# A change to a kernel

A Trainium2 kernel in Tile. Each change is traced through the code before it is run; then its result is given, and at the end why.

## The inputs

From the reference program:

~~~python
D_MODEL = 1024
BATCH = 1
SEQ = 256
DEPTH = 2
GRID_W = 64
CTX_LEN = 256
N_MIXERS = 2
HEAD_DIM = 64
N_HEADS = D_MODEL // HEAD_DIM
DECAY_LORA = 64
AAA_LORA = 64
GATE_LORA = 128
CONV_W = 3
N_EXPERTS = 16
N_GROUPS = 4
EXPERTS_PER_GROUP = N_EXPERTS // N_GROUPS
TOP_K = 2
EXPERT_DIM = 512
N_RWKV = (DEPTH + N_MIXERS - 1) // N_MIXERS
N_SCONV = DEPTH // N_MIXERS
RMS_EPS = 1e-6
GN_EPS = 64e-5
L2_EPS = 1e-12
kernel_name = 'hybrid_rwkv7_shortconv_grouped_moe_prefix_dit'
_drawn_inputs = setup_inputs
def setup_inputs(seed: int = 0) -> dict:
    key = jax.random.key(seed)
    ks = iter(jax.random.split(key, 48))
    def nrm(shape, scale):
        return scale * jax.random.normal(next(ks), shape, jnp.float32)
    def uni(shape, lo, hi):
        return jax.random.uniform(next(ks), shape, jnp.float32, lo, hi)
    d, na, nb = D_MODEL, N_RWKV, N_SCONV
    inv = d ** -0.5
    return {
        'x': nrm((BATCH, SEQ, d), 1.0),
        'c': nrm((BATCH, d), 1.0),
        'ctx': nrm((BATCH, CTX_LEN, d), 1.0),
        'c_ctx': nrm((d,), 1.0),
        'ada_w': nrm((DEPTH, d, 6 * d), 0.5 * inv),
        'ada_b': nrm((DEPTH, 6 * d), 0.01),
        'norm_g': 1.0 + nrm((DEPTH, 2, d), 0.02),
        'rw_mu': uni((na, 6, d), 0.0, 1.0),
        'rw_w_rkv': nrm((na, 3, d, d), inv),
        'rw_w0': uni((na, 2, d), -6.0, -1.0),
        'rw_w1': nrm((na, 2, d, DECAY_LORA), inv),
        'rw_w2': nrm((na, 2, DECAY_LORA, d), 0.1 * DECAY_LORA ** -0.5),
        'rw_a0': nrm((na, 2, d), 0.1),
        'rw_a1': nrm((na, 2, d, AAA_LORA), inv),
        'rw_a2': nrm((na, 2, AAA_LORA, d), 0.5 * AAA_LORA ** -0.5),
        'rw_g1': nrm((na, d, GATE_LORA), inv),
        'rw_g2': nrm((na, GATE_LORA, d), GATE_LORA ** -0.5),
        'rw_k_k': 0.85 + nrm((na, d), 0.05),
        'rw_k_a': 1.0 + nrm((na, d), 0.05),
        'rw_r_k': nrm((na, N_HEADS, HEAD_DIM), 0.1),
        'rw_gn_w': 1.0 + nrm((na, d), 0.02),
        'rw_gn_b': nrm((na, d), 0.01),
        'rw_w_o': nrm((na, d, d), inv),
        'sc_w_in': nrm((nb, d, 3 * d), inv),
        'sc_conv': nrm((nb, CONV_W, d), CONV_W ** -0.5),
        'sc_w_out': nrm((nb, d, d), inv),
        'router_w': nrm((d, N_EXPERTS), inv),
        'router_b': nrm((N_EXPERTS,), 0.01),
        'moe_w_gate': nrm((DEPTH, N_EXPERTS, d, EXPERT_DIM), inv),
        'moe_w_up': nrm((DEPTH, N_EXPERTS, d, EXPERT_DIM), inv),
        'moe_w_down': nrm((DEPTH, N_EXPERTS, EXPERT_DIM, d), EXPERT_DIM ** -0.5),
        'final_g': 1.0 + nrm((d,), 0.02),
    }
def setup_inputs(seed=0):
    import zlib
    import numpy as np
    out = dict(_drawn_inputs(seed))
    spreads = {}
    factors = {'rw_w1': 8.0,
     'rw_w2': 4.591,
     'rw_r_k': 3.033,
     'rw_gn_w': 11.347,
     'rw_gn_b': 40.907,
     'final_g': 23.84}
    for name, (base, spread) in spreads.items():
        noise = np.random.default_rng([zlib.crc32(name.encode()), seed]).standard_normal(out[name].shape)
        drawn = base * np.exp(spread * noise) if base else spread * noise
        out[name] = __import__('jax').numpy.asarray(drawn.astype(out[name].dtype))
    for name, factor in factors.items():
        out[name] = (out[name] * factor).astype(out[name].dtype)
    return out
~~~

## The kernel

This version passes the check below. Parts that the changes do not touch are left out, as marked.

~~~python
import itertools
from contextlib import ExitStack
import numpy as np
import concourse.bass as bass
import concourse.tile as tile
from concourse import mybir
F32 = mybir.dt.float32
F32R = mybir.dt.float32r
AF = mybir.ActivationFunctionType
ALU = mybir.AluOpType
AX = mybir.AxisListType
PSUM = bass.MemoryType.PSUM
DRAM = bass.MemoryType.DRAM
D = 1024
T = 256
TC = 256
TT = T + TC
P = 128
# ... lines 19 to 78 left out
_CN = [("ident", 128), ("i2", 64), ("maskb", 128), ("unit", 2), ("maskg", 256), ("maskh", 64),
# ... lines 80 to 86 left out
def _constants():
# ... lines 88 to 90 left out
    def put(name, a):
        a = np.broadcast_to(np.asarray(a, np.float32).reshape(a.shape[0], -1), (P, dict(_CN)[name]))
# ... lines 93 to 98 left out
    put("unit", np.stack([p % 32 < 16, p % 32 >= 16], 1))
# ... lines 100 to 107 left out
    put("iota", np.broadcast_to(p[None], (P, P)))
    put("gidx", np.broadcast_to(4.0 - np.tile(np.arange(4), 2)[None], (P, 8)))
    put("eidx", np.broadcast_to(16.0 - np.tile(np.arange(16), 2)[None], (P, 32)))
    return c
class Kern:
    def __init__(self, tc, nc, io):
        self.tc, self.nc, self.io = tc, nc, io
    def split(self, hi, lo, src):
        self.nc.scalar.copy(hi, src)
# ... lines 117 to 124 left out
    def k(self, name, a=0, b=None):
        w = dict(_CN)[name]
        t, o = (self.cst, 0) if CO[name] < NC1 else (self.cst2, NC1)
        return t[:, CO[name] - o + a:CO[name] - o + (w if b is None else b)]
# ... lines 129 to 134 left out
        ring = self.ring if self.nw % (nb + ne) < nb else self.extra
# ... lines 136 to 138 left out
    def extra_ring(self, es, n, name):
        self.extra = es.enter_context(self.tc.tile_pool(name=name, bufs=n))
# ... lines 141 to 144 left out
    def ada(self, l, cg, into=None, ps=None):
        nc = self.nc
        ws = [self.wpiece(self.io["ada"][l, cg][:, 2048 * hf:2048 * hf + 2048], into and into[hf]) for hf in range(2)]
# ... lines 148 to 158 left out
        nc.vector.tensor_add(self.mod[l][:, cg * 4:cg * 4 + 4, :], t[:, :, 0:2],
                             self.v("ada_b", l * 48 + cg * 4, 4).unsqueeze(2).broadcast_to([P, 4, 2]))
    def adas(self, n):
        for _ in range(n):
            if self.todo:
                for _ in self.ada(*self.todo.pop(0)):
                    pass
                yield
    def rms_spread(self, ps, nt, pool, psum):
# ... lines 168 to 172 left out
        for t in range(nt):
            nc.tensor.transpose(pb[:, t * P:t * P + P], rs[:, 2 * t:2 * t + 1].broadcast_to([P, P]), self.k("ident"))
# ... lines 175 to 181 left out
    def setup(self, es):
        tc, nc, io = self.tc, self.nc, self.io
        self.nw, self.nextra, self.nring = 0, 0, 2
        self.keep = es.enter_context(tc.tile_pool(name="keep", bufs=1))
        self.ring = es.enter_context(tc.tile_pool(name="ring", bufs=2))
        self.small = es.enter_context(tc.tile_pool(name="small", bufs=1))
# ... lines 188 to 201 left out
    def rwkv_proj(self, right):
        tc, nc, io = self.tc, self.nc, self.io
        xsr = right.enter_context(tc.tile_pool(name="p1xr", bufs=1, side="right"))
        wsp = right.enter_context(tc.tile_pool(name="p1ws", bufs=2, side="right"))
        vop = right.enter_context(tc.tile_pool(name="p1vo", bufs=2, side="right"))
        psr = right.enter_context(tc.tile_pool(name="p1pr", bufs=2, side="right", space=PSUM))
        with ExitStack() as es:
            big = es.enter_context(tc.tile_pool(name="p1big", bufs=1))
            xsl = es.enter_context(tc.tile_pool(name="p1xl", bufs=1))
            tmp = es.enter_context(tc.tile_pool(name="p1tmp", bufs=2))
            psl = es.enter_context(tc.tile_pool(name="p1ps", bufs=2, space=PSUM))
            self.extra_ring(es, 2, "p1ring")
            ps2 = es.enter_context(tc.tile_pool(name="p1n", bufs=2, space=PSUM))
# ... lines 215 to 224 left out
                h = wsp.tile([P, *n], F32R, tag="wh", name="wh")
# ... lines 226 to 249 left out
            raw.append(self.wpiece(io["rk"][1, 0][:, 2048:]))
# ... lines 251 to 272 left out
            def columns(half):
                c = slice(4 * half, 4 * half + 4)
                made = []
                for which, (a, b, h, k) in zip((1, 0), cols):
                    i = nc.vector.scalar_tensor_tensor(a[:, c], self.mod[0][:, 8 + 4 * half:12 + 4 * half, which], 1.0,
                                                   self.v("norm_g", 4 * half, 4), op0=ALU.add, op1=ALU.mult)
                    made.append(i)
# ... lines 280 to 296 left out
            def mixing_k(out, fb):
# ... lines 298 to 301 left out
                hi = nc.scalar.copy(out[0][:, fb], x1[:, fb])
                eng = nc.gpsimd if fb % 2 and fb > GP else nc.vector
                return hi, eng.tensor_sub(out[1][:, fb], x1[:, fb], out[0][:, fb].bitcast(F32))
            def behind(instructions):
                es = ExitStack()
                for i in instructions:
                    es.enter_context(tc.issue_after(i.ins))
                return es
            def mixing(which, n, out, where, start=None):
# ... lines 311 to 316 left out
                for fb in range(NB):
# ... lines 318 to 322 left out
                    nc.scalar.copy(out[0][:, fb], t)
# ... lines 324 to 327 left out
            def advance(n):
                for _ in range(n):
                    while todo and next(todo[0], 0) == 0:
                        todo.pop(0)
            def drain(gen):
                for _ in gen:
# ... lines 334 to 337 left out
            def defer(*gens):
# ... lines 339 to 341 left out
                for g in gens:
                    if next(g, 0) != 0:
                        pend.append(g)
# ... lines 345 to 347 left out
            def proj_fm(x, wi, n, done, steps, begun=()):
# ... lines 349 to 354 left out
                for i in range(0, len(begun), 2):
# ... lines 356 to 358 left out
                    ready.append(wsplit(self.wpiece(piece(i // 2 + 2))))
# ... lines 360 to 369 left out
            def k_done(fb, pt):
                kt = tmp.tile([P, TT], F32, tag="ko", name="ko", bufs=3)
                nc.scalar.copy(kt, pt)
# ... lines 373 to 385 left out
                nc.scalar.copy(rx, rn.unsqueeze(2).broadcast_to([P, 8, 64]))
# ... lines 387 to 394 left out
            def r_done(fb, pt):
                rt = tmp.tile([P, TT], F32, tag="ko", name="ro", bufs=3)[:, :T]
                nc.scalar.copy(rt, pt)
# ... lines 398 to 400 left out
            def prepare(which, n, where, start=None):
                mix[which] = []
                g = mixing(which, n, mix[which], where, start)
                todo.append(g)
                return g
            def lora(which, j, n, func, dst):
# ... lines 407 to 418 left out
                for d in range(2):
                    hi, lo = slice(64 * d, 64 * d + 64), slice(64 - 64 * d, 128 - 64 * d)
                    nc.scalar.copy(dst[d][hi], t[hi])
# ... lines 422 to 444 left out
                gate = [i for fb in range(4) for i in mixing_k(mix[1], fb)][-4:]
            if not GW:
                split = [wsplit(raw[0], 2)]
            if GN:
                with behind(i if CI < 2 else gate[:CN]):
                    for fb in range(4, NB):
                        neighbours(fb)
            gate = gate if CI == 2 else [i for fb in range(4) for i in mixing_k(mix[1], fb)][-4:]
            with behind(gate):
                begin(0)
                next(ada[1])
                split.append(wsplit(raw[1]))
                begin(1)
                next(ada[3])
                for fb in range(4, NB):
                    premix(fb)
                    if fb == FA:
                        next(ada[1], 0)
                next(ada[3], 0)
                columns(1)
            late = [i for fb in range(4, NB) for i in mixing_k(mix[1], fb)][-4:]
            gate = late if GA else gate
            g = prepare(3, TT, ("L1", "L0"), modulate)
            proj_fm(mix[1], 1, TT, k_done, 1, begun)
            drain(g)
            drain(self.adas(PH1[0]))
            g = prepare(0, T, ("R0",))
            advance(3)
            lora(3, 0, TT, AF.Tanh, self.tw)
            drain(g)
            drain(self.adas(PH1[1]))
            g = [prepare(5, T, ("R1",)), prepare(4, TT, ("L0", "L1"))]
            proj_fm(mix[0], 0, T, r_done, 2)
            drain(g[0])
            drain(self.adas(PH1[2]))
            lora(5, 2, T, AF.Sigmoid, self.sg)
            drain(g[1])
            drain(self.adas(PH1[3]))
            g = prepare(2, TT, ("R0", "R1"))
            advance(4)
            lora(4, 1, TT, AF.Copy, self.ta)
            drain(g)
            drain(self.adas(PH1[4]))
        def project_v():
            xh, xl = mix[2]
            for half in range(2):
                for q in range(2):
                    wh, wl = wsplit(self.wpiece(io["wv"][half][:, 2048 * q:2048 * q + 2048]), WV)
                    wh = wh.rearrange("p (k m) -> p k m", k=NB)
                    wl = wl.rearrange("p (k m) -> p k m", k=NB)
                    for tt in range(4):
                        pt = psr.tile([P, 512], F32, tag="proj", name="vps")[:, :256]
                        for kc in range(NB):
                            s = slice(tt * P, tt * P + P)
                            self.mm3(pt, (xh[:, kc, s], xl[:, kc, s]), (wh[:, kc], wl[:, kc]),
                                     kc == 0, kc == NB - 1)
                        vt = vop.tile([P, 256], F32, tag="vo", name="vo")
                        nc.vector.tensor_copy(vt, pt)
                        o = half * 512 + q * 256
                        nc.sync.dma_start(self.v_d[tt * P:tt * P + P, o:o + 256], vt)
                        yield
        return project_v()
    def rwkv_wkv(self, project_v, right, h, outer):
        tc, nc, io = self.tc, self.nc, self.io
        with ExitStack() as es:
            kw = dict(reuse_waits="tile")
            early = es.enter_context(ExitStack())
            two = early.enter_context(tc.tile_pool(name="p2two", bufs=2, **kw))
# ... lines 513 to 519 stand in the diff
                    (eng or nc.gpsimd).memset(t, fill)
                return t
            def sets(pool, n):
                return {k: [[static([P, 4, w], f"{k}{n}{d}{w}", None, pool) for w in (64, P)] for d in range(2)]
                        for k in (("rd", "gq", "hk") if n < 2 else ("rd", "hk"))}
            al_bd = static([P, NCH, P], "al_bd")
            be_bd = static([P, 4, P], "be_bd")
            ka_bd = static([P, 4, P], "ka_bd")
            b_bd = [static([P, NCH, P], f"b_bd{d}", eng=nc.vector) for d in range(2)]
            at_bd = [static([P, NCH, P], f"at_bd{d}", None) for d in range(2)]
            maps = [sets(st, 0)]
# ... lines 531 to 537 stand in the diff
            kah = st.tile([P, NB], F32, name="kah")
            kai = st.tile([P, NB], F32, name="kai")
            nc.vector.tensor_scalar_mul(kah, self.v("k_a", 0, 8), 0.5)
            nc.vector.tensor_scalar(kai, kah, -1.0, 1.0, op0=ALU.mult, op1=ALU.add)
            wah = st.tile([P, 32], F32, name="wah")
            nc.vector.tensor_scalar_mul(wah, self.v("w0", 0, 32), 0.5)
            def halves(fn):
                for h in range(2):
                    fn(h, slice(64 * h, 64 * h + 64))
            def c64(t):
                return t.rearrange("p (c t) -> p c t", t=64)
            def pcopy(out, in_):
                nc.gpsimd.tensor_scalar_mul(out, in_, 1.0)
            class Pair:
                pass
            def load(fb):
                q = Pair()
                q.fb = fb
                q.fs = fs = slice(fb * P, fb * P + P)
                q.kt = two.tile([P, TT], F32, tag="kt", name="kt", bufs=1)
                nc.sync.dma_start(q.kt, self.k_d[fb])
                q.kk = two.tile([P, TT], F32, tag="kkh", name="kkh", bufs=1)
                nc.sync.dma_start(q.kk, self.kk_d[fb])
                l2 = two.tile([P, 4 * P], F32, tag="l2", name="l2", bufs=1)
                nc.sync.dma_start(l2, io["lora2"][fb][:, :4 * P])
                q.l2 = [two.tile([P, 4 * P], F32R, tag=f"l2{i}", name=f"l2{i}", bufs=1) for i in range(2)]
                nc.scalar.copy(q.l2[0], l2)
                (nc.vector if fb in L2E else nc.gpsimd).tensor_sub(q.l2[1], l2, q.l2[0].bitcast(F32))
                q.rt = two.tile([P, T], F32, tag="rt", name="rt", bufs=1)
                nc.sync.dma_start(q.rt, self.r_d[fb])
                q.ea = [None] * 2
                q.yg = h[:, fb, :]
                q.b = [b_bd[2 * (fb % 2) + d] for d in range(2)]
                q.at = [at_bd[2 * (fb % 2) + d] for d in range(2)]
                q.rd, q.hk, q.gq = maps[fb % 3]["rd"], maps[fb % 3]["hk"], maps[fb % 2]["gq"]
                return q
            def load_late(q):
                fb, fs = q.fb, q.fs
                q.vt = two2.tile([P, 2, P], F32, tag="vt", name="vt", bufs=2)
                nc.sync.dma_start(q.vt, self.v_d[TC:TT, fs].rearrange("(a p) f -> p a f", p=P))
                q.g2 = two2.tile([P, P], F32, tag="g2", name="g2", bufs=2)
                nc.sync.dma_start(q.g2, io["lora2"][fb][:, 4 * P:])
                q.vbd = v_bd[fb % 2]
                halves(lambda h, hs: nc.sync.dma_start(
                    q.vbd[hs, :, hs], self.v_d[:, fb * P + 64 * h:fb * P + 64 * h + 64]
                    .rearrange("(c s) f -> s c f", s=64)))
            def first(q, d):
                fb, o = q.fb, -1 if d else 1
                wp = pp.tile([P, 512], F32, tag="ada", name="wp")
                for i in range(2):
                    nc.tensor.matmul(wp, q.l2[i][:, d * P:d * P + P], self.tw[d], start=i == 0, stop=i == 1)
                ap_ = pp.tile([P, 512], F32, tag="ada", name="ap_")
                for i in range(2):
                    nc.tensor.matmul(ap_, q.l2[i][:, (2 + d) * P:(3 + d) * P], self.ta[d], start=i == 0, stop=i == 1)
                ws = el.tile([P, TT], F32, tag="ws", name="ws")
                nc.scalar.activation(ws, wp, AF.Tanh, bias=wah[:, 8 * d + fb:8 * d + fb + 1], scale=0.5)
                at = el.tile([P, TT], F32, tag="at", name="at", bufs=2)
                nc.scalar.activation(at, ap_, AF.Tanh, bias=wah[:, 16 + 8 * d + fb:16 + 8 * d + fb + 1], scale=0.5)
                yield
                if O2:
                    nc.scalar.activation(ws, ws, AF.Identity, bias=self.k("one2", 0, 1))
                else:
                    nc.vector.tensor_scalar_add(ws, ws, 1.0)
                ls = c64(el.tile([P, TT], F32, tag="ls", name="ls", bufs=2))
                nc.vector.tensor_tensor_scan(out=ls.rearrange("p c t -> p (c t)")[:, ::o],
                                             data0=rst.rearrange("p c t -> p (c t)"), data1=ws[:, ::o],
                                             initial=0.0, op0=ALU.mult, op1=ALU.add)
# ... lines 605 to 613 left out
            def second(q, d):
# ... lines 615 to 621 left out
                if d == 0:
# ... lines 623 to 625 left out
                        q.kdsum = two2.tile([P, T], F32, tag="kdl", name="kdl", bufs=1)
                    q.apl = two.tile([P, 2, NCH, 64], F32, tag="apl", name="apl")
                    pcopy(q.kdsum, kd[:, TC:])
                else:
                    nc.gpsimd.tensor_add(q.kdsum, q.kdsum, kd[:, TC:])
                    nc.vector.scalar_tensor_tensor(q.kdsum, q.kdsum, self.v("r_k", fb), q.rt,
                                                   op0=ALU.mult, op1=ALU.mult)
                yield
                q.bk = bk = el.tile([P, 2 * TT], F32, tag="bk", name="bk").rearrange("p (c a t) -> p c a t", a=2, t=64)
                nc.vector.scalar_tensor_tensor(at, at, 1.0, q.kk, op0=ALU.add, op1=ALU.mult)
                nc.vector.scalar_tensor_tensor(bk[:, :, 0, ::o], c64(at), 0.5, ex, op0=ALU.mult, op1=ALU.mult)
                (nc.gpsimd if OK else nc.vector).tensor_mul(bk[:, :, 1, :], c64(kd), ex)
                halves(lambda h, hs: nc.scalar.copy(be_bd[hs, :, hs], bk[hs, 4:, 0, :]))
                halves(lambda h, hs: nc.scalar.copy(ka_bd[hs, :, hs], bk[hs, 4:, 1, :]))
                rdc, rdl = q.rd[d]
                i2b = self.k("i2").unsqueeze(1).broadcast_to([P, 4, 64])
                nc.gpsimd.tensor_mul(rdc, i2b, tot[:, 0:4].broadcast_to([P, 4, 64]))
                nc.gpsimd.tensor_mul(rdl[:, :, 0:64], i2b, tot[:, 4:8].broadcast_to([P, 4, 64]))
                (nc.gpsimd if OL else nc.vector).tensor_mul(rdl[:, :, 64:], c64(q.rt), incl[:, 4:8])
                yield
            def pre(q, d):
                bt = el.tile([P, 4, P], F32, tag="ws", name="bt")
                nc.gpsimd.tensor_mul(bt, q.bk[:, :4].rearrange("p c a t -> p c (a t)"),
                                     q.ea[d][4][:, 0:4].broadcast_to([P, 4, P]))
                mb = self.k("maskb", 64 * d, 64 * d + 64).unsqueeze(1).broadcast_to([P, 4, 64])
                for g in range(2):
                    w = 64 if g == 0 else P
                    cs = slice(4 * g, 4 * g + 4)
                    pab = pq_.tile([P, 4, P], F32, tag="q", name="pab")
                    for j in range(4):
                        nc.tensor.matmul(pab[:, j], al_bd[:, 4 * g + j],
                                         q.bk[:, 4 * g + j].rearrange("p a t -> p (a t)"), start=True, stop=True)
                    nc.scalar.copy(q.apl[:, d, cs, :], pab[:, :, 0:64])
                    if OB >> g & 1:
                        bt_ = el.tile([P, 4, 64], F32, tag="bm", name="bm")
                        nc.scalar.copy(bt_, pab[:, :, 64:])
                        halves(lambda h, hs: nc.gpsimd.tensor_mul(q.b[d][hs, cs, hs], bt_[hs], mb[hs]))
                    else:
                        halves(lambda h, hs: nc.vector.tensor_mul(q.b[d][hs, cs, hs], pab[hs, :, 64:], mb[hs]))
                    yield
                    pat = pq_.tile([P, 4, P], F32, tag="q", name="pat")
                    for j in range(4):
                        nc.tensor.transpose(pat[:, j], al_bd[:, 4 * g + j], self.k("ident"))
                    nc.scalar.copy(q.at[d][:, cs], pat)
                    yield
                    if g == 0:
                        pq = pq_.tile([P, 4, P], F32, tag="q", name="pq")
                        for j in range(4):
                            nc.tensor.transpose(pq[:, j], bt[:, j], self.k("ident"))
                        for i, dst in enumerate((q.gq[d][0], q.hk[d][0])):
                            halves(lambda h, hs: nc.scalar.copy(dst[hs], pq[64 * i:64 * i + 64, :, hs]))
                        yield
                        continue
                    for dst, stat, mk in ((q.gq[d][1], be_bd, "maskg"), (q.hk[d][1], ka_bd, "maskh")):
                        pq = pq_.tile([P, 4, P], F32, tag="q", name="pq")
                        for j in range(4):
                            nc.tensor.matmul(pq[:, j], stat[:, j], q.rd[d][1][:, j], start=True, stop=True)
                        if mk == "maskh":
                            nc.scalar.copy(dst[:, :, :64], pq[:, :, :64])
                            mq = self.k("maskh") if d else self.k("maskg", 64, P)
                            nc.vector.tensor_mul(dst[:, :, 64:], pq[:, :, 64:], mq.unsqueeze(1).broadcast_to([P, 4, 64]))
                        else:
                            mq = self.k("maskg", P * d, P * d + P)
                            nc.vector.tensor_mul(dst, pq, mq.unsqueeze(1).broadcast_to([P, 4, P]))
                        yield
            def inverse(q):
                for b in range(4):
# ... lines 693 to 702 stand in the diff
                for kk in range(31):
                    m, n = kk // 2 + 1, 31 - kk
                    u = el.tile([P, 144], F32, tag="lv", name="lv")
                    u = u[:, :m * n].rearrange("p (c i) -> p c i", i=n)
                    nc.vector.tensor_mul(u, a_l[:, kk:kk + 1, kk + 1:].broadcast_to([P, m, n]),
                                         t_l[:, 0:m, kk:kk + 1].broadcast_to([P, m, n]))
                    nc.vector.tensor_sub(t_l[:, 0:m, kk + 1:], t_l[:, 0:m, kk + 1:], u)
                    yield
                nc.vector.transpose(out=t_d.rearrange("p u j -> p j u"), in_=t_l)
                yield
            def solve(q, d):
                for b in range(4):
                    qs = slice(32 * b, 32 * b + 32)
                    nc.scalar.copy(d_bd[qs, :, qs].rearrange("p c (m a) -> p c m a", a=2),
                                   t_d.rearrange("p (a u) m -> p u m a", a=2)[qs, 8 * d:8 * d + 8])
                for h in range(2):
                    hs = slice(64 * h + 32, 64 * h + 64)
                    (nc.scalar.copy if OE else nc.vector.tensor_copy)(ao_bd[hs, :, 64 * h:64 * h + 32], q.apl[hs, d, :, 0:32])
                def product(g, stat, rhs, js=range(4), pq=None, stop=True):
                    w = 64 if g == 0 else P
                    new = pq is None
                    if new:
                        pq = pq_.tile([P, 4, P], F32, tag="q", name="pq")[:, :, :w]
                    for j in js:
                        nc.tensor.matmul(pq[:, j], stat[:, 4 * g + j], rhs[:, j], start=new and (stop or j == 0),
                                         stop=stop, skip_group_check=not stop or not new)
                    return pq
                y0, u, py = [None] * 2, [None] * 2, [None] * 2
                tk = el.tile([P, TT], F32, tag="kd", name="kd")
                tb = el.tile([P, 2 * TT], F32, tag="bk", name="bk")
                for g in range(2):
                    w = 64 if g == 0 else P
                    y0[g] = (tk, tb)[g][:, :4 * w].rearrange("p (j w) -> p j w", w=w)
                    py[g] = product(g, d_bd, q.gq[d][g], stop=not O6 >> g & 1)
                    nc.scalar.copy(y0[g], py[g])
                    yield
                for g in range(2):
                    w = 64 if g == 0 else P
                    u[g] = (tk, tb)[g][:, 4 * w:8 * w].rearrange("p (j w) -> p j w", w=w)
                    nc.scalar.activation(u[g], product(g, ao_bd, y0[g]), AF.Copy, scale=-1.0 if O6 >> g & 1 else 1.0)
                    yield
                for g in range(2):
                    if O6 >> g & 1:
                        nc.scalar.copy(y0[g], product(g, d_bd, u[g], pq=py[g]))
                    else:
                        nc.vector.tensor_sub(y0[g], y0[g], product(g, d_bd, u[g]))
                    yield
                for g in range(2):
                    j0, j1 = ((1 - d, 4 - d), (0, 4))[g]
                    nc.vector.tensor_sub(q.rd[d][g][:, j0:j1], q.rd[d][g][:, j0:j1],
                                         product(g, q.at[d], y0[g], range(j0, j1))[:, j0:j1])
                    yield
                    nc.vector.tensor_sub(q.hk[d][g], q.hk[d][g], product(g, q.b[d], y0[g]))
                    yield
            def chain(q):
                q.yt = yt = two2.tile([P, 2, P], F32, tag="yt", name="yt", bufs=1)
                po = [[None] * NCH for _ in range(2)]
                def where(i, d):
                    return i // 4, (3 - i % 4 if d else i % 4)
                def hpart(i, d):
                    g, j = where(i, d)
                    m = 64 if g == 0 else P
                    po[d][i] = pc.tile([P, 512], F32, tag="pc", name="po")[:m, :P]
                    nc.tensor.matmul(po[d][i], q.hk[d][g][:, j], q.vbd[:, 4 * g + j], start=True, stop=i == 0)
                for i in range(NCH):
                    for d in range(2):
                        g, j = where(i, d)
# ... lines 770 to 773 left out
                        if i < NCH - 1:
                            sn = s_bd[d][(i + 1) % 2]
                            nc.vector.tensor_copy(sn[0:64, 0:64], p[0:64, 0:64])
                            nc.scalar.copy(sn[64:, 64:], p[0:64, 64:])
                        if g == 1:
                            y = yt[64 * (j % 2):64 * (j % 2) + 64, j // 2, :]
                            if i < 6:
                                nc.scalar.copy(y, p[64:, :])
# ... lines 782 to 784 left out
            def finish(q):
# ... lines 786 to 794 left out
                nc.gpsimd.tensor_mul(bv, bv, bn.unsqueeze(2).broadcast_to([P, 4, 64]))
# ... lines 796 to 800 left out
                nc.vector.tensor_sub(y4, y4, mean.unsqueeze(2).broadcast_to([P, 4, 64]))
# ... lines 802 to 805 left out
                nc.vector.tensor_mul(y4, y4, mean.unsqueeze(2).broadcast_to([P, 4, 64]))
# ... lines 807 to 820 left out
                    yield from g
            def late(n, gen):
                for _ in range(n):
                    yield
                yield from gen
            def drive(*gw):
                gens = [[g, w, 0.0] for g, w in gw if g is not None]
                while gens:
                    x = min(gens, key=lambda x: x[2])
                    try:
                        next(x[0])
                        x[2] += 1.0 / x[1]
                    except StopIteration:
                        gens.remove(x)
            def urgent(gen, n):
                done = object()
                while True:
                    with tc.high_priority(n):
                        if next(gen, done) is done:
                            return
                    yield
            def both(q):
                yield from second(q, 0)
                yield from first(q, 1)
                yield from pre(q, 0)
                yield from second(q, 1)
                yield from pre(q, 1)
            cur = load(0)
            drive((project_v, 16), (adas(PV), PV), (seq(first(cur, 0), both(cur), inverse(cur)), 57))
            right.close()
            two2 = es.enter_context(tc.tile_pool(name="p2two2", bufs=2, side="right", **kw))
            st3 = es.enter_context(tc.tile_pool(name="p2st3", bufs=1, side="right", **kw))
            solving = es.enter_context(ExitStack())
            st2 = solving.enter_context(tc.tile_pool(name="p2st2", bufs=1, side="right", **kw))
            pc = es.enter_context(tc.tile_pool(name="p2pc", bufs=2, space=PSUM, **kw))
            b_bd += [static([P, NCH, P], f"b_bd{2 + d}", 0.0, st2) for d in range(2)]
            at_bd += [static([P, NCH, P], f"at_bd{2 + d}", None, st2) for d in range(2)]
            maps += [sets(st3, 1), sets(st2, 2)]
            nxt = load(1)
            d_bd = static([P, NCH, P], "d_bd", 0.0, st2, nc.vector)
            ao_bd = static([P, NCH, P], "ao_bd", 0.0, st2, nc.vector)
            if not VB:
                v_bd = [static([P, NCH, P], f"v_bd{i}", 0.0, st3) for i in range(2)]
                s_bd = [[static([P, P], f"s_bd{d}{i}", 0.0, st3) for i in range(2)] for d in range(2)]
            if not VB:
                load_late(cur)
            for i, _ in enumerate(seq(first(nxt, 0), both(nxt))):
                if VB and i == VB:
                    v_bd = [static([P, NCH, P], f"v_bd{i}", 0.0, st3) for i in range(2)]
                    s_bd = [[static([P, P], f"s_bd{d}{i}", 0.0, st3) for i in range(2)] for d in range(2)]
                    load_late(cur)
            prev = None
            for fb in range(NB):
                inv = inverse(nxt) if nxt else iter(())
                half = itertools.islice(inv, SPLIT)
                nn = load(fb + 2) if fb + 2 < NB else None
                drive((seq(solve(cur, 0), solve(cur, 1)), 20), (half, SPLIT),
                      (finish(prev) if prev else None, 3), (adas(ADA1[fb]), ADA1[fb]),
                      (late(LATE if fb else LATE0, first(nn, 0)) if nn else None, (LATE if fb else LATE0) + 2))
                if nxt:
                    load_late(nxt)
                    drive((chain(cur), 16), (inv, 33 - SPLIT), (both(nn) if nn else None, 22),
                          (adas(ADA2[fb]), ADA2[fb]))
                prev, cur, nxt = cur, nxt, nn
            early.close()
            solving.close()
            self.open_post(outer)
# ... lines 888 to 894 stand in the diff
                if kc == NB - 2:
                    nc.sync.dma_start(h, io["x"].rearrange("p (f t) -> p f t", f=NB)[:, :, TC:])
                wh, wl = self.wnext(NB)
                for fo in range(NB):
                    pt = acc[fo // 2][:, fo % 2]
                    for i, (w, y) in enumerate(((wh, yh), (wh, yl), (wl, yh))):
                        nc.tensor.matmul(pt, w[:, fo], y[:, kc], start=kc + fo % 2 + i == 0,
                                         stop=kc == NB - 1 and i == 2, skip_group_check=True)
                    yield
            drive((urgent(seq(chain(prev), finish(prev)), 200), 19),
                  (seq(*[project(kc, h[:, kc]) for kc in range(NB - 1)]), 7 * NB),
                  (adas(ADA2[NB - 1]), ADA2[NB - 1]))
            assert not self.todo
            for fo, _ in enumerate(project(NB - 1, prev.yg)):
                self.residual(0, 2, fo, h, acc[fo // 2][:, fo % 2])
                ro.block(fo - 1)
            self.ahead(4)
            ro.block(NB - 1)
        return ro
    def sources(self):
        io = self.io
        def pieces(*tiles):
            for src in tiles:
                for q in range(src.shape[-1] // 2048):
                    yield src[:, 2048 * q:2048 * q + 2048]
        def experts(l):
            for e in range(E + 1):
                if e < E:
                    yield from pieces(io["wg"][l, e], io["wu"][l, e])
                if e:
                    yield from pieces(io["wd"][l, e - 1])
        yield from pieces(*[io["wo"][i] for i in range(NB // 2)])
        yield from experts(0)
        for i in (2, 3, 4, 5, 0, 1):
            yield from pieces(io["sc_in"][i])
        yield from pieces(io["sc_out"][0], io["sc_out"][1])
        yield from experts(1)
    def ahead(self, n):
        while len(self.ready) < n:
            if not self.loaded:
                src = next(self.src, None)
                if src is None:
                    return
                t = self.wpiece(src)
                self.loaded += [t[:, :1024], t[:, 1024:]]
            w = self.loaded.pop(0)
            h = self.ws.tile([P, 1024], F32R, tag="wh", name="wh")
            l = self.ws.tile([P, 1024], F32R, tag="wl", name="wl")
            self.nc.scalar.copy(h, w)
            self.nsplit += 1
            eng = self.nc.gpsimd if self.nsplit % self.pool_share == 0 else self.nc.vector
            eng.tensor_sub(l, w, h.bitcast(F32))
            self.ready.append((h, l))
    def wnext(self, k):
        self.ahead(1)
        w = self.ready.pop(0)
        self.ahead(AHEAD)
        return [x.rearrange("p (k n) -> p k n", k=k) for x in w]
    def fill(self, *groups):
        pt = self.ps.tile([P, 512], F32, tag="m", name="fillps")
        self.open = []
        for i, g in enumerate(groups):
            a = self.ada(*g, ps=pt[:, P * i:P * i + P])
            next(a)
            next(a)
            self.open.append(a)
    def filled(self):
        for a in self.open:
            next(a, None)
        self.open = []
    def dense(self, act, n, done, first=1, before=None):
        fo = 0
        while fo < NB:
            ws = [self.wnext(NB) for _ in range(1 if fo else first)]
            pts = [self.ps.tile([P, 512], F32, tag="m", name="dps")[:, :n] for _ in ws]
# ... lines 970 to 980 left out
    def square(self, pool, h, fb, acc, dve=True):
        sq = acc[:, fb] if fb < 2 else pool.tile([P, T], F32, tag="sq", name="sq", bufs=4)
        self.nc.scalar.activation(sq, h[:, fb], AF.Square)
        if 1 < fb < NB - 1:
            eng = self.nc.vector if dve and fb % 2 == 0 else self.nc.gpsimd
            eng.tensor_add(acc[:, fb % 2], acc[:, fb % 2], sq)
        return sq
    def inv_rms(self, pool, acc, last, touch=None):
        nc = self.nc
        pr = self.ps.tile([P, 512], F32, tag="m", name="rmsps")
        for t in range(2):
            for i, sq in enumerate((acc[:, 1], acc[:, 0], last)):
# ... lines 993 to 1004 left out
    def touch(self, func, after, scale=1.0):
        self.nc.scalar.activation(self.small.tile([P, 1], F32, tag="touch", name="touch"), after[:, 0:1], func,
                                  scale=scale)
    def spread(self, pool, rs):
        pb = self.ps.tile([P, 512], F32, tag="m", name="rmspb")[:, :T]
        for t in range(2):
            self.nc.tensor.transpose(pb[:, t * P:t * P + P], rs[:, 2 * t:2 * t + 1].broadcast_to([P, P]),
# ... lines 1012 to 1015 left out
        self.nc.scalar.copy(sb, pb)
        return sb
    def open_post(self, es):
        tc, nc, io = self.tc, self.nc, self.io
        post = es.enter_context(tc.tile_pool(name="post", bufs=1))
        self.extra_ring(es, NRING, "moring")
        self.ws = es.enter_context(tc.tile_pool(name="ws", bufs=WSB))
# ... lines 1023 to 1028 left out
    def run(self, stop=None):
        tc, nc, io = self.tc, self.nc, self.io
        with ExitStack() as es:
            self.setup(es)
            dr = es.enter_context(tc.tile_pool(name="dr", bufs=1, space=DRAM))
# ... lines 1034 to 1038 left out
            with ExitStack() as e2:
                mid = e2.enter_context(tc.tile_pool(name="mid", bufs=1, side="right"))
                self.tw, self.ta = [[mid.tile([P, TT], F32R, name=f"{n}{d}") for d in range(2)] for n in ("tw", "ta")]
                self.sg = mid.tile([P, T], F32, name="sg")
                self.ps_ada = e2.enter_context(tc.tile_pool(name="psada", bufs=2, space=PSUM))
                right = e2.enter_context(ExitStack())
# ... lines 1045 to 1049 left out
            self.ps = es.enter_context(tc.tile_pool(name="ps", bufs=2, space=PSUM))
            self.moe(0, h, ro, lambda step: self.conv(h, step))
            self.moe(1, h, self.ro, lambda step: self.final(h, step))
    def final(self, h, step):
        tc, nc = self.tc, self.nc
        with self.tc.tile_pool(name="fin", bufs=2) as pool:
            hn = pool.tile([P, NB, T], F32, name="hn", bufs=1)
            acc = pool.tile([P, 4, T], F32, name="acc2", bufs=1)
            pr = self.ps.tile([P, 512], F32, tag="m", name="rmsps")
            for fb in range(NB):
# ... lines 1060 to 1063 left out
                sq = pool.tile([P, T], F32, tag="sq", name="sq", bufs=4) if b else acc[:, a]
                nc.scalar.activation(sq, h[:, fb], AF.Square)
                if b:
                    add = (nc.vector if a == 3 else nc.gpsimd).tensor_add(acc[:, a], acc[:, a], sq)
                    if a == 2:
                        added = add
                    for t in range(2):
                        nc.tensor.matmul(pr[:, 2 * t:2 * t + 2], acc[:, a, t * P:t * P + P], self.k("one2"),
# ... lines 1072 to 1081 left out
            for i in range(4):
                f = slice(2 * i, 2 * i + 2)
                nc.vector.tensor_mul(hn[:, f], h[:, f], pb.unsqueeze(1).broadcast_to([P, 2, T]))
                (nc.sync, nc.scalar)[i % 2].dma_start(out[:, f], hn[:, f])
    def conv(self, h, step):
        tc, nc, io = self.tc, self.nc, self.io
        n = T + 2
        with ExitStack() as es:
            narrow, self.ps = self.ps, Turns(self.ps, es.enter_context(tc.tile_pool(name="cvps", bufs=2, space=PSUM)))
            self.fill(*FILL[1])
            self.ro = ro = Routing(self, 1, h, self.ps, "m")
            pool = es.enter_context(tc.tile_pool(name="cv", bufs=2))
            one = es.enter_context(tc.tile_pool(name="cv1", bufs=1))
# ... lines 1095 to 1098 left out
            acc = one.tile([P, 2, T], F32, name="acc1")
            a, b = self.mod_cols(1, 0, 2, 0, "l1")
            bb = b.unsqueeze(2).broadcast_to([P, NB, 2])
# ... lines 1102 to 1112 left out
            for fb in range(NB):
                last = self.square(pool, h, fb, acc, SQ & 1)
# ... lines 1115 to 1117 left out
            def norm():
                pb.append(self.spread(pool, self.inv_rms(pool, acc, last)))
# ... lines 1120 to 1157 left out
    def first_max(self, pool, oh, val, n, idx, tag):
# ... lines 1159 to 1163 left out
        nc.vector.tensor_tensor(out=o3, in0=v3, in1=m.unsqueeze(2).broadcast_to([P, 2, n]), op=ALU.is_equal)
        nc.vector.tensor_mul(oh, oh, idx)
        nc.vector.tensor_reduce(m, o3, axis=AX.X, op=ALU.max)
        nc.vector.tensor_tensor(out=o3, in0=idx.rearrange("p (t n) -> p t n", n=n),
                                in1=m.unsqueeze(2).broadcast_to([P, 2, n]), op=ALU.is_equal)
    def route_groups(self, ro, pool):
# ... lines 1170 to 1181 left out
        nc.vector.tensor_add(sel.rearrange("p (t e) -> p t e", t=2), s3,
                             self.v("rb", 0, 16).unsqueeze(1).broadcast_to([P, 2, 16]))
# ... lines 1184 to 1200 left out
    def route_experts(self, pool, s, sel, gh):
# ... lines 1202 to 1208 left out
        nc.vector.tensor_mul(m4, sel.rearrange("p (g e) -> p g e", e=4), gh.unsqueeze(2).broadcast_to([P, 8, 4]))
        nc.vector.tensor_add(m4, m4, low.unsqueeze(2).broadcast_to([P, 8, 4]))
# ... lines 1211 to 1221 left out
        nc.vector.tensor_mul(c3, c3, den.unsqueeze(2).broadcast_to([P, 2, 16]))
# ... lines 1223 to 1233 left out
    def moe(self, l, h, ro, then):
        tc, nc, io = self.tc, self.nc, self.io
        with ExitStack() as outer:
            psa = outer.enter_context(tc.tile_pool(name="mopa", bufs=1, space=PSUM))
            es = outer.enter_context(ExitStack())
            one, h2t = ro.one, ro.h2t
            es.push(ro.outer)
            psy = es.enter_context(tc.tile_pool(name="mopy", bufs=2, space=PSUM))
# ... lines 1242 to 1248 left out
            pool = es.enter_context(tc.tile_pool(name="mo", bufs=2))
            acc = [t[:, f] for t in [psa.tile([P, NB // 2, T], F32, name=f"acc{i}") for i in range(2)]
# ... lines 1251 to 1262 left out
            def gates(g, i, grp, tag=""):
# ... lines 1264 to 1270 left out
                nc.scalar.copy(st, pt[:, :T])
# ... lines 1272 to 1274 left out
            def scatter(yh, yl, st, first, last, blocks=range(NB)):
# ... lines 1276 to 1278 left out
                for fb, i in order:
                    nc.tensor.matmul(acc[fb], (yh, yl)[i][:, fb * P:fb * P + P], st,
                                     start=first and fb % 2 + i == 0, stop=last and i == 1, skip_group_check=True)
            def gather(g0, both=False):
# ... lines 1283 to 1308 left out
                gx.append((g, xe))
# ... lines 1310 to 1345 left out
            for _ in gather(0, True):
# ... lines 1347 to 1351 left out
            def rest():
                with tc.If(over > P):
                    for grp in range(4):
# ... lines 1355 to 1367 left out
                        for j in range(4):
                            e = 4 * grp + j
                            outs = []
                            for name in ("wg", "wu"):
# ... lines 1372 to 1376 left out
                                outs.append(pt)
# ... lines 1378 to 1384 left out
                            for hf in range(2):
# ... lines 1386 to 1391 left out
                                nc.scalar.copy(yo, pt)
                                for f in range(4):
                                    nc.tensor.matmul(acc[hf * 4 + f], yo[:, f * P:f * P + P], st.bitcast(F32),
                                                     start=False, stop=True, skip_group_check=True)
            out = mid = more = None
            for e in range(E + 1):
# ... lines 1398 to 1421 left out
                if mid is not None:
                    if e % 4 == 1:
                        y = [psy.tile([P, 512], F32, tag="y", name="y") for _ in range(2)]
# ... lines 1425 to 1430 left out
            then(lambda fb: self.residual(l, 5, fb, h, acc[fb]))
class Turns:
    def __init__(self, *pools):
        self.pools, self.n = pools, 0
    def tile(self, *a, **kw):
        self.n += 1
        return self.pools[self.n % 2].tile(*a, **kw)
class Routing:
    def __init__(self, kern, l, h, ps, tag):
        self.kern, self.l, self.h, self.ps, self.tag = kern, l, h, ps, tag
        nc = kern.nc
        self.outer, self.es = ExitStack(), ExitStack()
        self.one = self.outer.enter_context(kern.tc.tile_pool(name=f"mo1{l}", bufs=1))
        self.h2t = [self.one.tile([P, 2, D], F32R, name=f"h2t{i}") for i in range(2)]
        pool = self.pool = self.es.enter_context(kern.tc.tile_pool(name=f"ro{l}", bufs=2))
# ... lines 1446 to 1450 left out
        self.acc = pool.tile([P, 2, T], F32, name="acc3", bufs=1)
    def begin(self):
        nc, kern, rwb = self.kern.nc, self.kern, self.rwb
        self.a, self.b = kern.mod_cols(self.l, 24, 2 * self.l + 1, 0, f"m{self.l}")
        if IDD:
            (nc.scalar, nc.gpsimd, nc.sync)[IDD - 1].dma_start(
                self.idrw[:, :, :P], kern.io["cst"][:, CO["ident"]:CO["ident"] + P].unsqueeze(1).broadcast_to([P, NB, P]))
        else:
            nc.gpsimd.tensor_scalar_mul(self.idrw[:, :, :P], kern.k("ident").unsqueeze(1).broadcast_to([P, NB, P]), 1.0)
        nc.vector.tensor_mul(self.idrw[:, :, P:], kern.rw, self.a.unsqueeze(2).broadcast_to([P, NB, E]))
        nc.vector.tensor_mul(rwb, kern.rw, self.b.unsqueeze(2).broadcast_to([P, NB, E]))
# ... lines 1462 to 1464 left out
    def tile(self, name):
        return self.ps.tile([P, 512], F32, tag=self.tag, name=name)
    def block(self, fb):
# ... lines 1468 to 1473 left out
        self.last = kern.square(self.pool, self.h, fb, self.acc)
# ... lines 1475 to 1478 left out
        nc.scalar.copy(self.ht[:, :, fb], pt[:, :, :P])
    def norm(self, pool):
        self.rs = self.kern.inv_rms(pool, self.acc, self.last, AF.Sigmoid)
# ... lines 1482 to 1496 left out
def host_inputs(inp):
# ... lines 1498 to 1512 left out
    vec = np.concatenate([z.reshape(-1, P).T for z in cols]
                         + [np.broadcast_to(f["router_b"][None], (P, E))], 1)
# ... lines 1515 to 1556 left out
~~~

## The check

Each version is built for the chip and then run in the instruction-level simulator with its race detector on. The run must end, and the outputs must be finite and agree with the reference within bounds. A version can fail by a data race, a semaphore race, a deadlock, NaN or inf, wrong values, a read of memory that it has not written, or a refusal by the build. The simulator fills memory that was never written with NaN and refuses most reads of bytes that still belong to an earlier tile. Tile gives a tile its slot at its first write; tiles of one tag take their slots in the order in which the code first writes them, while other ready work may be reordered; a deadlock over slots is found when the kernel is built. The race detector takes semaphore waits and drains, with what follows from them, as order. Queue order serves between TensorE's matmuls and transposes, except in the row-tile case below; on another engine it does not order a compute instruction's write after an earlier compute instruction's read, whatever the distance. It also counts as data races, when nothing orders them, two engines on one PSUM bank and 32-partition quadrant, reads included; two matmuls from different row tiles of one tiling mode into one bank and quadrant; and two Pool instructions in which different Q7 cores both read or both write the same 16 partitions, the cores being counted from each operand's start partition. A wait on an engine's compute instruction covers its earlier compute instructions. Most reads of SBUF or PSUM bytes last written under another tensor's name are refused, padding included.

## Change 1, to the kernel above

~~~diff
--- before.py
+++ after.py
@@ -513,7 +513,8 @@
             el = early.enter_context(tc.tile_pool(name="p2el", bufs=1, **kw))
             st = early.enter_context(tc.tile_pool(name="p2st", bufs=1, **kw))
             pp = self.ps_ada
-            pq_ = es.enter_context(tc.tile_pool(name="p2pq", bufs=4, space=PSUM, **kw))
+            pq_ = es.enter_context(tc.tile_pool(name="p2pq", bufs=3, space=PSUM, **kw))
+            pst = es.enter_context(tc.tile_pool(name="p2pt", bufs=1, space=PSUM, **kw))
             def static(shape, name, fill=0.0, pool=None, eng=None):
                 t = (pool or st).tile(shape, F32, name=name)
                 if fill is not None:
@@ -531,7 +532,11 @@
             peb = [static([P, NCH, 65], f"peb{d}", 1.0) for d in range(2)]
             a_d = static([P, 16, 32], "a_d", None)
             a_l = static([P, 32, 32], "a_l", None)
-            t_l = static([P, 16, 32], "t_l", None)
+            t_l = static([P, 16, 32], "t_l", None, pst)
+            t_0 = static([P, 16, 32], "t_0")
+            for a in range(2):
+                nc.gpsimd.tensor_scalar_mul(t_0.rearrange("p m r -> p (m r)")[:, a:a + 511:34],
+                                            self.k("unit", a, a + 1).broadcast_to([P, 16]), 1.0)
             t_d = static([P, 32, 16], "t_d", None)
             rst = static([P, NCH, 64], "rst", 1.0)
             nc.gpsimd.memset(rst[:, :, 0:1], 0.0)
@@ -693,10 +698,7 @@
                     qs = slice(32 * b, 32 * b + 32)
                     cs = slice(32 * (b % 2), 32 * (b % 2) + 32)
                     nc.scalar.copy(a_d[qs], q.apl.rearrange("p d c t -> p (d c) t")[qs, :, cs])
-                nc.gpsimd.memset(t_l, 0.0)
-                for a in range(2):
-                    pcopy(t_l.rearrange("p m r -> p (m r)")[:, a:a + 511:34],
-                          self.k("unit", a, a + 1).broadcast_to([P, 16]))
+                nc.scalar.copy(t_l, t_0)
                 nc.vector.transpose(out=a_l.rearrange("p j (a u) -> p j a u", a=2),
                                     in_=a_d.rearrange("p u j -> p j u").unsqueeze(2).broadcast_to([P, 32, 2, 16]))
                 yield
@@ -888,7 +890,8 @@
             ro = Routing(self, 0, h, pc, "pc")
             ro.begin()
             yh, yl = [t.rearrange("p t f -> p (t f)").rearrange("p (f t) -> p f t", t=T) for t in ro.h2t]
-            acc = [pq_.tile([P, 2, T], F32, tag="q", name="oacc") for _ in range(4)]
+            acc = [pq_.tile([P, 2, T], F32, tag="q", name="oacc") for _ in range(3)]
+            acc.append(t_l.rearrange("p m r -> p (m r)").rearrange("p (a t) -> p a t", a=2))
             prev.yg = ro.pool.tile([P, T], F32, name="yg7", bufs=1)
             def project(kc, src):
                 self.split(yh[:, kc], yl[:, kc], src)
~~~

### Trace

1. The diff, hunk by hunk.
- Hunk 1: `p2pq` (PSUM, tag "q") goes from 4 to 3 slots; a new PSUM pool `p2pt`, bufs=1, on `es`.
- Hunk 2: `t_l` [128,16,32] fp32 moves from SBUF pool `st` to `pst`; new SBUF tile `t_0`, zeroed and given a pattern by two GpSimd writes.
- Hunk 3: in `inverse`, the GpSimd memset and two `pcopy` on `t_l` become `nc.scalar.copy(t_l, t_0)`.
- Hunk 4: three `oacc` tiles from tag "q"; the fourth accumulator is a [128,2,256] view of `t_l`.

2. PSUM banks. `t_l` is 16·32·4 = 2048 bytes per partition, one bank. Before `right.close()`: `psada` 2, `p1pr` 2, `p2pq` 3, `p2pt` 1, total 8. Afterwards `p2pc` takes 2 in place of `p1pr`, again 8. The old sum was 2+2+4 = 8. SBUF gains `t_0` and loses `t_l` in the same pool `st`, 2048 bytes each, so the total is unchanged.

3. Pattern in `t_0`. `static` has fill 0.0, so the memset covers the tile. For a=0 the slice `0:511:34` gives 0, 34, ..., 510, 16 elements; for a=1, `1:512:34` gives 1, ..., 511, 16 elements. Both match `broadcast_to([P, 16])`. Flat index 34m+a is row m, column 2m+a, as the removed code wrote. Both operands start at partition 0, so each Q7 core stays on its own 16 partitions. The memset precedes the two writes on one tile, and Tile tracks that dependency. `t_0` is never written again, and its last reader is the last `inverse`, before `early.close()`.

4. Does GpSimd still touch `t_l`? The Trainium skill, page "PSUM — Partial Sum Buffer", says GpSimd has no PSUM access. `static(..., None, pst)` skips the memset because fill is None. Hunk 3 removes the other Pool writes. The remaining users are ScalarE, VectorE and TensorE. The removed block carried only waits on `t_l` itself, and the ScalarE copy inherits them: after the previous transpose's read, before the first `tensor_mul`.

5. VectorE operands. The same page allows one tensor input from PSUM per VectorE instruction and 4-byte writes only.
- `tensor_mul(u, a_l..., t_l[:, 0:m, kk:kk + 1]...)`: `a_l` in SBUF, one PSUM input.
- `tensor_sub(t_l[...], t_l[...], u)`: one PSUM input, fp32 PSUM output, `u` in SBUF.
- kk=0: m=1, n=31. kk=15: m=8, n=16, 128 elements. kk=16: m=9, n=15, 135, within 144. kk=30: m=16, n=1. All lie inside the bank, which the ScalarE copy wrote whole.
- `nc.vector.transpose(out=t_d..., in_=t_l)` now reads fp32 from PSUM. The transpose table in the Trainium skill, page "DMA: Bandwidth & Descriptors", lists the VectorE path as SBUF to SBUF; the PSUM access table grants VectorE reads of any dtype. Neither states a refusal. This point stays open as a build risk.

6. Two engines on the bank of `t_l`? The tile owns its bank. ScalarE copy, VectorE chain, transpose, next copy are each tied by read/write dependencies on overlapping bytes. The copy writes all 2048 bytes, so it conflicts with every VectorE access, and waits are generated.

7. Three slots of tag "q": is a fourth tile ever needed while three wait on it?
- `pre`: `pab`, `pat`, `pq` each have all readers written before the `yield`. `at_bd` and `b_bd` destinations are static tiles.
- `solve`: `py[0]` and `py[1]` are copied at once. If a bit of `O6` is set, `py[g]` stays live until `product(g, d_bd, u[g], pq=py[g])`. `O6` is defined in lines left out.
- Worst case `O6`=3: py[0] slot A, py[1] slot B, product for u[0] slot C, read by its activation. The product for u[1] takes C after that read, which needs only y0[0]. The third loop allocates nothing. Peak is 3.
- What interleaves with `solve`? The first `drive` holds `half`, `finish(prev)`, `adas` and `first(nn, 0)`. `first` uses `pp`; `inverse` allocates no PSUM. `both(nn)`, which uses "q", is in the second `drive`, after `solve` is fully written. The PSUM use of `finish` is in lines left out; a short-lived "q" tile there passes through C in write order.
- With in-order first writes, each printed allocation finds a slot whose release depends only on earlier-written work.

8. Three `oacc` tiles hold all three slots until the residuals. They are allocated after the last `solve`; what follows is `chain(prev)` and `Routing`, both on `pc`, `adas`, and `finish(prev)`. The passing code held 4 of 4 slots across `finish(prev)`, with release only after `project(7, prev.yg)`, which needs `finish`. A late "q" tile in `finish` would have cycled there, so 3 of 3 adds no new cycle.

9. `acc[3]` as a view of `t_l`. Shape 512 = 2 × 256, T=256. It serves fo=6 (columns 0–255) and fo=7 (256–511). `start=kc + fo % 2 + i == 0` is true at kc=0, fo=6, i=0. That matmul clears the written-bits over the whole bank, all four quadrants, and overwrites columns 0–255. At kc=0, fo=7, i=0, start is false, bits are clear, so it overwrites the old `t_l` data rather than adding. i=1, 2 and kc=1..7 accumulate. ScalarE and VectorE writes never set the bits, and that start matmul cleared them, so the inverse leftovers do not enter the sum. The output is fp32, 256 columns, inside one bank.

10. Order and name. The last `inverse` is for pair 7, begun at fb=6 (`half`, then `inv` in the second `drive`). Its 33 yields are exhausted by `drive`. At fb=7 `nxt` is None. The first matmul on fo=6 writes bytes that the final transpose reads, and the view belongs to the same tile, so the write waits on it. `pst` is on `es`, not `early`, so `t_l` survives `early.close()`. The residual reads the bytes under the name `t_l`, written by TensorE under that name.

11. Residual against TensorE on that bank. In the last loop `residual(0, 2, 6, h, acc[3][:, 0])` is written at the yield after fo=6, before the fo=7 matmuls into the same bank. Same-bank pairs of two engines within one tile are serialized by Tile, so the fo=7 matmuls wait for that read. Those have start false and bits set, and they add to columns 256–511 correctly. The body of `residual` is left out.

12. Weighing. No printed line gives a certain fault. Open risks, in the order met: a build refusal of the VectorE transpose from PSUM (step 5), then a slot cycle with three "q" slots if unseen `finish` lines interleave badly with `py` (step 7). The riskiest new access is the fo=7 matmul onto stale `t_l` data, closed by `start=kc + fo % 2 + i == 0` firing at fo=6. The version is expected to pass.

Verdict before the run: it passes the check (chance of passing: 73 in 100).

### Result

The version passed the check. It also gave the right result on a Trainium2 chip.

## Why change 1 passed

A near version deadlocked:

~~~text
DeadlockException: Deadlock detected!
Tile oacc_6809 (needed by I-6901, InstMatmult from kernel.py::903) is waiting for a slot of tag 'q' of pool 'p2pq' (bufs=3); all of that tag's slots are held by oacc_6806, oacc_6807, oacc_6808.
Tile wh_6956 (needed by I-6958, InstTensorCopy from kernel.py::945) is waiting for a slot of tag 'wh' (without tag= or offset=, a tile's tag is its name) of pool 'ws' (bufs=4); all of that tag's slots are held by wh_6820, wh_6824, wh_6830, wh_6909.
[cut]
~~~

From that version to this one:

~~~diff
--- before.py
+++ after.py
@@ -891,5 +891,6 @@
             ro.begin()
             yh, yl = [t.rearrange("p t f -> p (t f)").rearrange("p (f t) -> p f t", t=T) for t in ro.h2t]
-            acc = [pq_.tile([P, 2, T], F32, tag="q", name="oacc") for _ in range(4)]
+            acc = [pq_.tile([P, 2, T], F32, tag="q", name="oacc") for _ in range(3)]
+            acc.append(t_l.rearrange("p m r -> p (m r)").rearrange("p (a t) -> p a t", a=2))
             prev.yg = ro.pool.tile([P, T], F32, name="yg7", bufs=1)
             def project(kc, src):
~~~

The change takes one PSUM bank from `p2pq` (bufs 4 to 3) and gives it to `t_l`. The easiest break is the output projection, which needs four accumulator banks live at once: `project` writes `acc[fo // 2][:, fo % 2]` for fo 0 to 7 at every kc, and the readers, the `self.residual` calls, come only in `project(NB - 1, prev.yg)`.

The near version kept `for _ in range(4)` on tag "q" with three slots. Its message says oacc_6809 waits for a slot of 'q' held by oacc_6806, oacc_6807 and oacc_6808. Those are released only after kc=7, whose weights need slots of 'wh' too, and by the message all four of these are held. The wait of wh_6956 on 'wh' likely follows from that stall. The rule comes from the code and the message: tiles of one tag live together cannot outnumber `bufs`. The original had four slots for four tiles.

`range(3)` plus `acc.append(t_l...)` makes it 3 of 3, with the fourth accumulator in the 2048-byte bank of `t_l`, idle after the last `inverse`. The leftovers there stay out of the sum: by the Trainium skill, page "PSUM — Partial Sum Buffer", the `start` matmul at fo=6 clears the bank's written-bits, so fo=7's first matmul overwrites.

The trace in hindsight. Steps 8 and 9 decided it: three `oacc` tiles in three slots, and `start=kc + fo % 2 + i == 0` clearing the bits of the bank of `t_l`.

Step 7 rested on left-out lines (`O6`, the PSUM use of `finish`), step 8 inferred `finish` from the passing code, and step 11 lacked the body of `residual`. The build and the correct run on the chip settle step 5's doubt: this fp32 VectorE transpose from PSUM is accepted and right. The build found no slot cycle, which settles step 7 for the kernel's value of `O6`; other values are not run.

To carry over. When a change lowers `bufs` of a PSUM pool, count at every use of its tag how many tiles stay live together until a late reader, and compare that with the new `bufs`. When an accumulator moves into a reused bank, check that the first matmul issued there has `start` set.
